# A change to a kernel

A Trainium2 kernel in Tile. Each change is traced through the code before it is run; then its result is given, and at the end why.

## The inputs

From the reference program:

~~~python
D_MODEL = 2048
BATCH = 1
SEQ = 512
DEPTH = 1
HEAD_DIM = 64
A_HEADS = 8
A_WIDTH = A_HEADS * HEAD_DIM
DILATED_PAIRS = ((128, 1), (512, 4), (2048, 16))
B_WIDTH = 512
CONV_WIDTH = 31
C_Q_HEADS = 16
C_KV_HEADS = 2
C_WIDTH = C_Q_HEADS * HEAD_DIM
C_WINDOW = 128
MIX_WIDTH = A_WIDTH + B_WIDTH + C_WIDTH
IN_WIDTHS = (A_WIDTH, A_WIDTH, A_WIDTH,
             B_WIDTH, B_WIDTH,
             C_WIDTH, C_KV_HEADS * HEAD_DIM, C_KV_HEADS * HEAD_DIM)
IN_WIDTH = sum(IN_WIDTHS)
D_FF = -(-(8 * D_MODEL) // (3 * 256)) * 256
BLOCK = 128
EPS = 1e-6
kernel_name = "hybrid_dilated_conformer_swa_sink_block"
_drawn_inputs = setup_inputs
def setup_inputs(seed: int = 0) -> dict:
    key = jax.random.key(seed)
    ks = jax.random.split(key, 17)
    f32 = jnp.float32
    nrm = lambda k, shp: jax.random.normal(k, shp, dtype=f32)
    return {
        "x": nrm(ks[0], (BATCH, SEQ, D_MODEL)),
        "norm1_g": 1.0 + 0.02 * nrm(ks[1], (DEPTH, D_MODEL)),
        "w_in": nrm(ks[2], (DEPTH, D_MODEL, IN_WIDTH)) * D_MODEL ** -0.5,
        "a_q_g": 1.0 + 0.02 * nrm(ks[3], (DEPTH, HEAD_DIM)),
        "a_k_g": 1.0 + 0.02 * nrm(ks[4], (DEPTH, HEAD_DIM)),
        "conv_w": nrm(ks[5], (DEPTH, CONV_WIDTH, B_WIDTH)) * CONV_WIDTH ** -0.5,
        "conv_b": 0.02 * nrm(ks[6], (DEPTH, B_WIDTH)),
        "conv_ln_g": 1.0 + 0.02 * nrm(ks[7], (DEPTH, B_WIDTH)),
        "conv_ln_b": 0.02 * nrm(ks[8], (DEPTH, B_WIDTH)),
        "c_q_g": 1.0 + 0.02 * nrm(ks[9], (DEPTH, HEAD_DIM)),
        "c_k_g": 1.0 + 0.02 * nrm(ks[10], (DEPTH, HEAD_DIM)),
        "c_sinks": 0.5 * nrm(ks[11], (DEPTH, C_Q_HEADS)),
        "w_out": nrm(ks[12], (DEPTH, MIX_WIDTH, D_MODEL)) * MIX_WIDTH ** -0.5,
        "norm2_g": 1.0 + 0.02 * nrm(ks[13], (DEPTH, D_MODEL)),
        "w_gate": nrm(ks[14], (DEPTH, D_MODEL, D_FF)) * D_MODEL ** -0.5,
        "w_up": nrm(ks[15], (DEPTH, D_MODEL, D_FF)) * D_MODEL ** -0.5,
        "w_down": nrm(ks[16], (DEPTH, D_FF, D_MODEL)) * D_FF ** -0.5,
    }
def setup_inputs(seed=0):
    import zlib
    import numpy as np
    out = dict(_drawn_inputs(seed))
    spreads = {}
    factors = {'norm1_g': 6.191,
     'a_q_g': 8.0,
     'a_k_g': 8.0,
     'conv_b': 17.287,
     'conv_ln_g': 35.366,
     'conv_ln_b': 36.42,
     'c_q_g': 8.0,
     'c_k_g': 8.0,
     'c_sinks': 200.0,
     'norm2_g': 12.438}
    for name, (base, spread) in spreads.items():
        noise = np.random.default_rng([zlib.crc32(name.encode()), seed]).standard_normal(out[name].shape)
        drawn = base * np.exp(spread * noise) if base else spread * noise
        out[name] = __import__('jax').numpy.asarray(drawn.astype(out[name].dtype))
    for name, factor in factors.items():
        out[name] = (out[name] * factor).astype(out[name].dtype)
    return out
~~~

## The kernel

This version passes the check below.

~~~python
from collections import defaultdict
from contextlib import ExitStack
import concourse.bass as bass
import concourse.tile as tile
from concourse import mybir
from concourse._compat import with_exitstack
from concourse.masks import make_identity
F32 = mybir.dt.float32
F32R = mybir.dt.float32r
I32 = mybir.dt.int32
AF = mybir.ActivationFunctionType
ALU = mybir.AluOpType
P = 128
T = 512
NT = T // P
D = 2048
KT = D // P
HD = 64
HALF = (slice(0, HD), slice(HD, 2 * HD))
EPS = 1e-6
BIG = -1.0e30
NF = 44
F_CHUNKS = [4, 8, 8, 8, 8, 8]
N_IN = 30
HEAD4 = 4
TAPS = 31
NB = 4
OUT_ORDER = (list(range(16)), [n + o for n in range(8) for o in (0, 8)])
TAP_TICKS = 1.3
SQ, VD, TD, EV = 3, 4, 2, 1
C_TICKS = (1, 6, 2, 2, 2, 2, 5, 1, 3)
A_TICKS = (0, 8, 2, 1, 3, 1, 3, 1, 2)
PROJ = ("bu0 bg0 bu1 bg1 cv ck cq0 bu2 cq3 cq1 cq5 bu3 cq2 bg2 cq7 "
        "bg3 ak2 cq4 ak0 av0 cq6 aq0 ak1 av1 aq1 av2 aq2 ak3 av3 aq3").split()
ROWS = "c0 c1 c2 c4 c5 c3 c7 b2 a0 c6 b1 b0 a1 b3 a2 a3".split()
N_SLOTS = 70
RAW_PLAIN = "22b sb 21 22a 11 sa 12".split()
RAW_DOWN = "21 22a 11 sa 12 22b sb".split()
RAW_BUFS = 7
RAW_EARLY = 5
SPLIT_BUFS = 3
X_AHEAD = 8
SPLIT_AHEAD = 2
ORDER = (5, 1, 7, 6, 2, 4, 3)
TH = T // 2
NJ = KT // 2
C_G1, C_G2, C_CW, C_CB, C_LG, C_LB, C_QK, C_SINK, C_ALL = 0, 16, 32, 156, 160, 164, 168, 172, 188
class Ticks:
    def __init__(self):
        self.now = 0
        self.due = defaultdict(list)
    def after(self, n, fn, *args):
        self.due[self.now + n].append((fn, args))
    def tick(self):
        for fn, args in self.due.pop(self.now, []):
            fn(*args)
        self.now += 1
    def drain(self):
        while self.due:
            self.tick()
class Heads(dict):
    def __init__(self, shared):
        super().__init__()
        self.shared = shared
    def __missing__(self, key):
        return self.shared[key]
@with_exitstack
def kernel_body(ctx: ExitStack, tc: tile.TileContext, xT, wi, wo, wgu, wd, cst_in, outT):
    nc = tc.nc
    cp = ctx.enter_context(tc.tile_pool(name="consts", bufs=1))
    wp = ctx.enter_context(tc.tile_pool(name="weights", bufs=1))
    sp = ctx.enter_context(tc.tile_pool(name="slots", bufs=N_SLOTS))
    ctx.enter_context(tc.manual_schedule())
    psum = {}
    def open_banks(**pools):
        if psum:
            psum.pop("stack").close()
        psum["stack"] = ctx.enter_context(ExitStack())
        for name, bufs in pools.items():
            psum[name] = psum["stack"].enter_context(
                tc.tile_pool(name=f"{name}{len(pools)}", bufs=bufs, space=bass.MemoryType.PSUM))
    open_banks(banks=8)
    ticks = Ticks()
    def slot(name, dt=F32, cols=T):
        return sp.tile([P, cols], dt, name=name, tag="s")
    def bank(name, cols=T):
        return psum["banks"].tile([P, cols], F32, name=name, tag="b")
    units = [wi[0][:, :T], wi[0][:, T:]] + [wi[u] for u in range(1, 2 * N_IN)]
    units += [wo[2 * n + half] for half in range(2) for n in OUT_ORDER[half]]
    f_at = [sum(F_CHUNKS[:c]) for c in range(len(F_CHUNKS))]
    entries, works = [], []
    sums = defaultdict(list)
    raws, held = {}, {}
    def take(buf, key, n=1024):
        assert buf not in held
        held[buf] = key
        raws[key] = (wp.tile([P, 1024], F32, name=f"w{key}", tag=f"raw{buf}", bufs=1), n)
        return raws[key][0]
    def drop(key):
        for buf in [b for b, k in held.items() if k == key]:
            held.pop(buf)
        return raws.pop(key)
    for u, unit in enumerate(units):
        entries.append((RAW_PLAIN[u % RAW_BUFS], u, unit))
        works.append((u, True, nc.vector if u < 2 * N_IN + 1 else nc.gpsimd))
    def group(p, m):
        w = {f"{i + 1}{k + 1}": wgu[4 * (2 * p + i) + 2 * m + k] for i in range(2) for k in range(2)}
        key = {n: (n, p, m) for n in ("11", "12", "21", "22", "s")}
        for n in ("21", "22", "11", "12"):
            entries.append((n + "ab"[m] if n == "22" else n, key[n], w[n]))
        u = len(works)
        def add(to, a, b, last=None):
            def go():
                if to == a:
                    out = raws[key[to]][0]
                else:
                    out = take("s" + "ab"[m], key[to])
                nc.gpsimd.tensor_add(out, raws[key[a]][0], raws[key[b]][0])
                if last:
                    drop(key[last])
            return go
        sums[u - 4].append(add("s", "21", "22"))
        sums[u - 3].append(add("21", "21", "11"))
        sums[u].append(add("s", "s", "11", "11"))
        sums[u + 2].append(add("s", "s", "12"))
        works.extend((key[n], last, None) for n, last in (
            ("s", False), ("11", False), ("21", True), ("s", False), ("12", True), ("22", True), ("s", True)))
    for p in range(NF // 2):
        for m in range(2):
            group(p, m)
    for c, nf in enumerate(F_CHUNKS):
        for n in range(KT):
            o = f_at[c] * P * D + n * P * nf * P
            unit = bass.AP(tensor=wd.tensor, offset=wd.offset + o, ap=[[nf * P, P], [1, nf * P]])
            entries.append((RAW_DOWN[(c * KT + n) % RAW_BUFS], ("d", c, n), unit))
            works.append((("d", c, n), True, nc.gpsimd))
    splits = {}
    at = {"entry": 0, "split": 0, "use": 0}
    def pump(limit):
        while at["entry"] < len(entries) and len(raws) < limit and entries[at["entry"]][0] not in held:
            buf, key, part = entries[at["entry"]]
            n = part.shape[-1]
            nc.sync.dma_start(take(buf, key, n)[:, :n], part)
            at["entry"] += 1
    def split_up_to(i):
        while at["split"] <= min(i, len(works) - 1):
            key, last, eng = works[at["split"]]
            t, n = drop(key) if last else raws[key]
            u = at["split"]
            hi = wp.tile([P, 1024], F32R, name=f"wh{u}", tag="hi", bufs=SPLIT_BUFS)
            lo = wp.tile([P, 1024], F32R, name=f"wl{u}", tag="lo", bufs=SPLIT_BUFS)
            if eng or "high" not in psum:
                eng = eng or nc.vector
                nc.scalar.copy(hi[:, :n], t[:, :n])
                eng.tensor_sub(lo[:, :n], t[:, :n], hi[:, :n].bitcast(F32))
            else:
                near = psum["high"].tile([P, 1024], F32R, name=f"wn{u}", tag="h")
                nc.scalar.copy(near, t)
                nc.scalar.copy(hi, t)
                nc.vector.tensor_sub(lo, t, near.bitcast(F32))
            splits[u] = (hi, lo)
            at["split"] += 1
    def sums_now():
        for fn in sums.pop(at["use"], ()):
            fn()
    def next_unit():
        sums_now()
        u = at["use"]
        at["use"] += 1
        split_up_to(u + SPLIT_AHEAD)
        pump(RAW_EARLY if u < 20 else RAW_BUFS)
        return splits.pop(u)
    def mm3(out, wh, wl, xh, xl, start, stop):
        nc.tensor.matmul(out, wh, xh, start=start, stop=False)
        nc.tensor.matmul(out, wh, xl, start=False, stop=False)
        nc.tensor.matmul(out, wl, xh, start=False, stop=stop)
    cst = cp.tile([P, C_ALL], F32, name="cst")
    nc.scalar.dma_start(cst, cst_in)
    xs = []
    def load_first(k):
        x = slot(f"x{k}")
        nc.sync.dma_start(x, xT[k])
        xs.append(x)
    for k in range(X_AHEAD):
        load_first(k)
        u = k if k < 2 else k // 2 + 1
        if u < RAW_EARLY and (k < 2 or k % 2 == 0):
            pump(u + 1)
    nhalf = cp.tile([P, 8], F32, name="nhalf")
    nc.vector.memset(nhalf, -0.5)
    early = cp.tile([P, 1], F32, name="early")
    nc.scalar.activation(early, nhalf[:, :1], AF.Square)
    ident = cp.tile([P, P], F32, name="ident")
    make_identity(nc, ident)
    ones = cp.tile([P, 1], F32, name="ones")
    nc.vector.memset(ones, 1.0)
    bones = cp.tile([P, 2], F32, name="bones")
    nc.vector.memset(bones, 0.0)
    nc.vector.memset(bones[0:HD, 0:1], 1.0)
    nc.vector.memset(bones[HD:P, 1:2], 1.0)
    def col(i):
        return cst[:, i:i + 1]
    def stat_rows(out, src, rhs):
        for i in range(NT):
            nc.tensor.matmul(out[:, i], src[:, i * P:(i + 1) * P], rhs, start=True, stop=True)
    def spread(src4, name, b=None):
        b = bank(name) if b is None else b
        for i in range(NT):
            nc.tensor.transpose(b[:, i * P:(i + 1) * P], src4[:, i:i + 1].to_broadcast([P, P]), ident)
        return b
    def small(name, cols=NT):
        return cp.tile([P, cols], F32, name=name, tag="small", bufs=24)
    mult_a = slot("mult_a")
    bias_a = slot("bias_a")
    bias_c = slot("bias_c", cols=2 * P)
    gqk = cp.tile([P, 2], F32, name="gqk")
    nsink = cp.tile([P, 16], F32, name="nsink")
    di = slot("di", I32)
    nc.gpsimd.iota(di, pattern=[[-1, T]], base=3 * P, channel_multiplier=1)
    di2 = slot("di2", I32)
    nc.gpsimd.iota(di2[:, :2 * P], pattern=[[-1, 2 * P]], base=P, channel_multiplier=1)
    def masks():
        df, m4, r = slot("df"), slot("m4", I32), slot("r")
        nc.vector.tensor_copy(df, di)
        nc.vector.tensor_single_scalar(m4, di, 3, op=ALU.bitwise_and)
        nc.vector.tensor_scalar(r, m4, 0.0, None, op0=ALU.is_equal)
        nc.vector.scalar_tensor_tensor(mult_a, df, 128.0, r, op0=ALU.is_le, op1=ALU.add)
        nc.vector.tensor_single_scalar(m4, di, 15, op=ALU.bitwise_and)
        nc.vector.tensor_scalar(r, m4, 0.0, None, op0=ALU.is_equal)
        nc.vector.tensor_add(mult_a, mult_a, r)
        nc.vector.scalar_tensor_tensor(mult_a, df, 0.0, mult_a, op0=ALU.is_ge, op1=ALU.mult)
        nc.vector.tensor_scalar(bias_a, mult_a, 0.0, BIG, op0=ALU.is_equal, op1=ALU.mult)
        nc.vector.tensor_copy(df[:, :2 * P], di2[:, :2 * P])
        nc.vector.tensor_scalar(r[:, :2 * P], df[:, :2 * P], 127.0, None, op0=ALU.is_le)
        nc.vector.scalar_tensor_tensor(r[:, :2 * P], df[:, :2 * P], 0.0, r[:, :2 * P], op0=ALU.is_ge, op1=ALU.mult)
        nc.vector.tensor_scalar(bias_c, r[:, :2 * P], 0.0, BIG, op0=ALU.is_equal, op1=ALU.mult)
        for i in range(2):
            nc.vector.scalar_tensor_tensor(gqk[:, i:i + 1], col(C_QK + 2 * i), 8.0, col(C_QK + 2 * i + 1),
                                           op0=ALU.mult, op1=ALU.mult)
        nc.vector.tensor_scalar(nsink, cst[:, C_SINK:C_SINK + 16], -1.0, None, op0=ALU.mult)
    h_hi, h_lo = [], []
    ssum = slot("ssum")
    def scaled(x, g, tag, k):
        hi, lo = slot(f"{tag}h{k}", F32R), slot(f"{tag}l{k}", F32R)
        nc.scalar.activation(hi, x, AF.Copy, scale=g)
        nc.vector.scalar_tensor_tensor(lo, x, g, hi.bitcast(F32), op0=ALU.mult, op1=ALU.subtract)
        return hi, lo
    def add_square(acc, x, k, tag):
        if k == 0:
            nc.scalar.activation(acc, x, AF.Square)
        else:
            sq = slot(f"{tag}{k}")
            nc.scalar.activation(sq, x, AF.Square)
            nc.vector.tensor_add(acc, acc, sq)
    def token_scale(acc, n, name, b=None):
        b = bank(name, NT) if b is None else b
        stat_rows(b[:, :, None], acc, ones)
        v, r = small(name + "v"), small(name + "r")
        nc.vector.tensor_scalar(v, b, 1.0 / n, EPS, op0=ALU.mult, op1=ALU.add)
        nc.gpsimd.tensor_tensor(r, v, nhalf[:, :NT], op=ALU.pow)
        return v, r
    g4 = [bank(f"in{j}") for j in range(HEAD4)]
    h_hl = {}
    for k in range(2):
        h_hl[k] = scaled(xs[k], col(C_G1 + k), "h", k)
        split_up_to(k)
    pump(RAW_EARLY)
    add_square(ssum, xs[0], 0, "sq")
    for k in range(KT):
        if k < 2 or k % 2 == 0:
            wh, wl = next_unit()
            o = 0
        if k + X_AHEAD < KT:
            load_first(k + X_AHEAD)
        if k + 2 < KT:
            h_hl[k + 2] = scaled(xs[k + 2], col(C_G1 + k + 2), "h", k + 2)
        if k + 1 < KT:
            add_square(ssum, xs[k + 1], k + 1, "sq")
        hi, lo = h_hl.pop(k)
        h_hi.append(hi)
        h_lo.append(lo)
        for j in range(HEAD4):
            mm3(g4[j], wh[:, o:o + P], wl[:, o:o + P], hi, lo, k == 0, k == KT - 1)
            o += P
    xs = None
    c64 = cp.tile([P, NT], F32, name="c64")
    r1b = slot("r1b")
    v1, r1 = token_scale(ssum, D, "n1")
    nc.vector.tensor_scalar(c64, v1, HD * EPS, None, op0=ALU.mult)
    masks()
    def project(name):
        b = bank(name)
        for half in range(2):
            wh, wl = next_unit()
            for kk in range(8):
                k = 8 * half + kk
                s = slice(kk * P, (kk + 1) * P)
                mm3(b, wh[:, s], wl[:, s], h_hi[k], h_lo[k], k == 0, k == KT - 1)
                if kk % 2 == 1:
                    ticks.tick()
        return b
    def spread_r1():
        b = spread(r1, "r1s")
        nc.scalar.copy(r1b, b)
    hconv, yconv = {}, {}
    def glu(j, bu, bg):
        t = slot(f"bg{j}")
        nc.vector.tensor_mul(t, bg, r1b)
        nc.scalar.activation(t, t, AF.Sigmoid)
        u = slot(f"bu{j}")
        nc.vector.tensor_mul(u, bu, r1b)
        nc.gpsimd.tensor_mul(u, u, t)
        hconv[j] = u
    def tap(j, i):
        w = TAPS - 1 - i
        c = col(C_CW + j * TAPS + w)
        if i == 0:
            yconv[j] = slot(f"y{j}")
            nc.vector.tensor_scalar(yconv[j], hconv[j], c, col(C_CB + j), op0=ALU.mult, op1=ALU.add)
        else:
            nc.vector.scalar_tensor_tensor(yconv[j][:, i:], hconv[j][:, :T - i], c, yconv[j][:, i:],
                                           op0=ALU.mult, op1=ALU.add)
        if i == TAPS - 1:
            hconv.pop(j)
    ln = {}
    def ln_sum():
        s = slot("lns")
        nc.vector.tensor_add(s, yconv[0], yconv[1])
        nc.vector.tensor_add(s, s, yconv[2])
        nc.vector.tensor_add(s, s, yconv[3])
        ln["s"] = s
    def ln_mean():
        b = bank("lnm", NT)
        stat_rows(b[:, :, None], ln.pop("s"), ones)
        ln["mu"] = small("mu")
        nc.vector.tensor_scalar(ln["mu"], b, 1.0 / 512, None, op0=ALU.mult)
    def ln_center():
        b = spread(ln["mu"], "mus")
        for j in range(NB):
            nc.vector.tensor_sub(yconv[j], yconv[j], b)
    def ln_square():
        ln["s"] = slot("lnv")
        for j in range(NB):
            add_square(ln["s"], yconv[j], j, "lq")
    def ln_var():
        ln["r"] = token_scale(ln.pop("s"), 512, "lv")[1]
    def ln_out(mix):
        b = spread(ln["r"], "lrs")
        for j in range(NB):
            nc.vector.tensor_mul(yconv[j], yconv[j], b)
        for j in range(NB):
            nc.scalar.activation(yconv[j], yconv[j], AF.Silu, bias=col(C_LB + j), scale=col(C_LG + j))
            mix[f"b{j}"] = yconv[j]
    def head_scales(b, name, then):
        raw = slot(name + "raw")
        nc.scalar.copy(raw, b)
        def flip():
            b2 = bank(name + "f")
            for i in range(NT):
                nc.tensor.transpose(b2[:, i * P:(i + 1) * P], raw[:, i * P:(i + 1) * P], ident)
            ticks.after(1, square, b2)
        def square(b2):
            sq = slot(name + "sq")
            nc.scalar.activation(sq, b2, AF.Square)
            ticks.after(1, total, sq)
        def total(sq):
            v = cp.tile([P, NT, 2], F32, name=name + "v", tag="hsv", bufs=3)
            nc.vector.tensor_reduce(v.rearrange("p a b -> p (a b)"), sq.rearrange("p (a b) -> p a b", b=HD),
                                    axis=mybir.AxisListType.X, op=ALU.add)
            nc.vector.tensor_add(v, v, c64[:, :, None].to_broadcast([P, NT, 2]))
            ticks.after(1, power, v)
        def power(v):
            r = cp.tile([P, NT, 2], F32, name=name + "r", tag="hsr", bufs=4)
            nc.gpsimd.tensor_tensor(r, v, nhalf.rearrange("p (a b) -> p a b", b=2), op=ALU.pow)
            then(r)
        ticks.after(SQ, flip)
        return raw
    def do_q(box, b, name):
        def then(r):
            box["rq"] = r
        raw = head_scales(b, name, then)
        box["q at"] = ticks.now + SQ + 4
        q = box["q"] = [slot(f"{name}{h}", F32R) for h in range(2)]
        def high():
            for h in range(2):
                nc.scalar.copy(q[h][HALF[h]], raw[HALF[h]])
            ticks.after(1, low)
        def low():
            for h in range(2):
                nc.vector.tensor_sub(q[h][HALF[1 - h]], raw[HALF[h]], q[h][HALF[h]].bitcast(F32))
        ticks.after(1, high)
    def do_k(box, b, name, gi):
        def then(r):
            ticks.after(2, widen, r)
        raw = head_scales(b, name, then)
        box["k at"] = ticks.now + SQ + TD + 10
        both = []
        def widen(r):
            wide = slot(name + "wide")
            nc.scalar.copy(wide.rearrange("p (a b c) -> p a b c", a=NT, b=2),
                           r[:, :, :, None].to_broadcast([P, NT, 2, HD]))
            ticks.after(1, flip, wide)
        def flip(wide):
            b2 = bank(name + "t")
            for i in range(NT):
                nc.tensor.transpose(b2[:, i * P:(i + 1) * P], wide[:, i * P:(i + 1) * P], ident)
            ticks.after(1, scale, b2)
        def scale(b2):
            for h in range(2):
                both.append(slot(f"{name}{h}"))
                nc.vector.scalar_tensor_tensor(both[h][HALF[h]], raw[HALF[h]], gqk[HALF[h], gi:gi + 1], b2[HALF[h]],
                                               op0=ALU.mult, op1=ALU.mult)
            ticks.after(1, twin)
        def twin():
            for h in range(2):
                nc.sync.dma_start(both[h][HALF[1 - h]], both[h][HALF[h]])
            ticks.after(TD, high)
        def high():
            box["k"] = [(slot(f"{name}h{h}", F32R), slot(f"{name}l{h}", F32R)) for h in range(2)]
            for h in range(2):
                nc.scalar.copy(box["k"][h][0], both[h])
            ticks.after(1, low)
        def low():
            for h, (hi, lo) in enumerate(box["k"]):
                nc.vector.tensor_sub(lo, both[h], hi.bitcast(F32))
    def do_v(box, b, name):
        vs = slot(name + "s")
        nc.vector.tensor_mul(vs, b, r1b)
        def flip():
            b2 = bank(name + "t")
            for i in range(NT):
                nc.tensor.transpose(b2[:, i * P:(i + 1) * P], vs[:, i * P:(i + 1) * P], ident)
            ticks.after(1, high, b2.rearrange("p (a b c) -> p a b c", a=NT, b=2))
        def high(src):
            box["v"] = [slot(f"{name}{h}", F32R).rearrange("p (a b c) -> p a b c", a=NT, b=2) for h in range(2)]
            for h in range(2):
                nc.scalar.copy(box["v"][h][:, :, h], src[:, :, h])
            ticks.after(1, low, src)
        def low(src):
            for h, v in enumerate(box["v"]):
                nc.vector.tensor_sub(v[:, :, 1 - h], src[:, :, h], v[:, :, h].bitcast(F32))
        box["v at"] = ticks.now + VD + 3
        ticks.after(VD, flip)
    UNITS = {
        "c": [[(0, 0, 128, 0), (1, 0, 256, 128)], [(2, 128, 256, 0), (3, 256, 256, 256)]],
        "a": [[(0, 0, 128, 0), (1, 0, 256, 128)], [(2, 0, 384, 0)], [(3, 0, 512, 0)]],
    }
    TBANKS = {
        "c": [[(0, 0, 1), (1, 1, 2)], [(2, 2, 3), (3, 3, 3)]],
        "a": [[(0, 0, 3)], [(1, 1, 3), (3, 3, 3)], [(2, 2, 3)]],
    }
    head_at = [0]
    def attention(kind, box, mix, mi, heads):
        ready, every, step, s1, sx, s2, fl, ev, we = C_TICKS if kind == "c" else A_TICKS
        name = mi
        us = UNITS[kind]
        mask = bias_c if kind == "c" else bias_a
        mw = mask.shape[-1]
        st = {}
        def head(h):
            es = {}
            d = cp.tile([P, 4, NT], F32, name=f"{name}d{h}", tag="soft", bufs=6)
            mx, nm, den, rd = (d[:, i] for i in range(4))
            banks = {}
            def scores(u):
                q = box["q"][h]
                kh, kl = box["k"][h]
                b = banks[u] = bank(f"{name}s{h}{u}")
                for i, k0, n, o in us[u]:
                    qs, ks = slice(i * P, (i + 1) * P), slice(k0, k0 + n)
                    nc.tensor.matmul(b[:, o:o + n], q[:, qs], kh[:, ks], start=True, stop=False)
                    nc.tensor.matmul(b[:, o:o + n], q[:, qs], kl[:, ks], start=False, stop=True)
            def top(u):
                b, rq = banks[u], box["rq"]
                s = slice(us[u][0][0], us[u][-1][0] + 1)
                for i, k0, n, o in reversed(us[u]):
                    nc.vector.tensor_tensor_reduce(b[:, o:o + n], b[:, o:o + n], mask[:, mw - n:],
                                                   op0=ALU.add, op1=ALU.max, scale=1.0, scalar=-3.0e38,
                                                   accum_out=mx[:, i:i + 1])
                nc.vector.scalar_tensor_tensor(nm[:, s], mx[:, s], -1.0, rq[:, s, h], op0=ALU.mult, op1=ALU.mult)
                if kind == "c":
                    nc.vector.tensor_scalar(nm[:, s], nm[:, s], nsink[:, heads[h]:heads[h] + 1], None, op0=ALU.min)
            def exps(u):
                b, rq = banks.pop(u), box["rq"]
                e = es[u] = slot(f"{name}e{h}{u}")
                s = slice(us[u][0][0], us[u][-1][0] + 1)
                for i, k0, n, o in us[u]:
                    acc = dict(accum_out=den[:, i:i + 1]) if kind == "c" else {}
                    nc.scalar.activation(e[:, o:o + n], b[:, o:o + n], AF.Exp, bias=nm[:, i:i + 1],
                                         scale=rq[:, i, h:h + 1], **acc)
                if kind == "c":
                    nc.scalar.activation(mx[:, s], nm[:, s], AF.Exp, bias=col(C_SINK + heads[h]))
            def norm(u):
                e = es[u]
                s = slice(us[u][0][0], us[u][-1][0] + 1)
                if kind == "c":
                    nc.vector.tensor_add(den[:, s], den[:, s], mx[:, s])
                else:
                    for i, k0, n, o in us[u]:
                        nc.vector.scalar_tensor_tensor(e[:, o:o + n], e[:, o:o + n], 1.0, mult_a[:, T - n:],
                                                       op0=ALU.mult, op1=ALU.mult, accum_out=den[:, i:i + 1])
                nc.vector.reciprocal(rd[:, s], den[:, s])
                for i, k0, n, o in us[u]:
                    nc.vector.tensor_scalar(e[:, o:o + n], e[:, o:o + n], rd[:, i:i + 1], None, op0=ALU.mult)
            ph, pl = {}, {}
            def block(i, j):
                for u, un in enumerate(us):
                    for ii, k0, n, o in un:
                        if ii == i:
                            f = o + j * P - k0
                            return es[u][:, f:f + P]
            def flip(t):
                b = bank(f"{name}t{h}{t}")
                o = 0
                for j, i0, i1 in TBANKS[kind][t]:
                    for i in range(i0, i1 + 1):
                        nc.tensor.transpose(b[:, o:o + P], block(i, j), ident)
                        o += P
                ticks.after(ev, high, t, b, o)
            def high(t, b, o):
                ph[t] = slot(f"{name}ph{h}{t}", F32R)
                nc.scalar.copy(ph[t][:, :o], b[:, :o])
                ticks.after(EV, low, t, b, o)
            def low(t, b, o):
                pl[t] = slot(f"{name}pl{h}{t}", F32R)
                nc.vector.tensor_sub(pl[t][:, :o], b[:, :o], ph[t][:, :o].bitcast(F32))
            def weigh():
                b = bank(f"{name}o{h}")
                vals = box["v"][h]
                first = True
                for t, tb in enumerate(TBANKS[kind]):
                    o = 0
                    for j, i0, i1 in tb:
                        n = (i1 + 1 - i0) * P
                        out = b[:, i0 * P:(i1 + 1) * P]
                        v = vals[:, j].rearrange("p a b -> p (a b)")
                        last = t == len(TBANKS[kind]) - 1 and j == tb[-1][0]
                        nc.tensor.matmul(out, v, ph[t][:, o:o + n], start=first, stop=False, skip_group_check=True)
                        nc.tensor.matmul(out, v, pl[t][:, o:o + n], start=False, stop=last, skip_group_check=True)
                        first = False
                        o += n
                ticks.after(1, out_high, b)
            def out_high(b):
                if h == 0:
                    st["mix"] = slot(f"mix_{mi}")
                nc.scalar.copy(st["mix"][HALF[h]], b[HALF[1 - h]])
                ticks.after(EV, out_rows, b)
            def out_rows(b):
                m = st["mix"]
                nc.vector.tensor_add(m[HALF[h]], m[HALF[h]], b[HALF[h]])
                if h == 1:
                    mix[mi] = m
                    if late:
                        ticks.after(1, split_mix, mi)
            at_v = (len(us) - 1) * step + s1 + sx + s2 + fl + len(TBANKS[kind]) - 1 + ev + EV + we
            t0 = max(ticks.now + ready, head_at[0], box["q at"] - s1, box["k at"], box["v at"] - at_v)
            head_at[0] = t0 + every
            t0 -= ticks.now
            for u in range(len(us)):
                tu = t0 + u * step
                ticks.after(tu, scores, u)
                ticks.after(tu + s1, top, u)
                ticks.after(tu + s1 + sx, exps, u)
                ticks.after(tu + s1 + sx + s2, norm, u)
            for t in range(len(TBANKS[kind])):
                ticks.after(t0 + (len(us) - 1) * step + s1 + sx + s2 + fl + t, flip, t)
            ticks.after(t0 + at_v, weigh)
        head(0)
        head(1)
    mix, late = {}, []
    m_hi, m_lo = {}, {}
    def split_mix(name):
        if name not in m_hi:
            m = mix.pop(name)
            hi, lo = slot(f"mh_{name}", F32R), slot(f"ml_{name}", F32R)
            nc.scalar.copy(hi, m)
            nc.vector.tensor_sub(lo, m, hi.bitcast(F32))
            m_hi[name], m_lo[name] = hi, lo
    ticks.after(1, spread_r1)
    ticks.after(2, glu, 0, g4[0], g4[1])
    ticks.after(2, glu, 1, g4[2], g4[3])
    g4 = None
    taps = [(j, i) for j in range(NB) for i in range(TAPS)]
    for n, (j, i) in enumerate(taps):
        ticks.after(3 + int(n * TAP_TICKS), tap, j, i)
    t_ln = 4 + int(len(taps) * TAP_TICKS)
    ticks.after(t_ln, ln_sum)
    ticks.after(t_ln + 2, ln_mean)
    ticks.after(t_ln + 4, ln_center)
    ticks.after(t_ln + 6, ln_square)
    ticks.after(t_ln + 9, ln_var)
    ticks.after(t_ln + 12, ln_out, mix)
    shared = {}
    boxes = {"c": shared}
    part = {}
    for name in PROJ[HEAD4:]:
        kind, what, j = name[0], name[1], name[2:]
        if name == PROJ[-1]:
            for n, row in enumerate(ROWS[:2]):
                ticks.after(4 + n, split_mix, row)
        b = project(name)
        if kind == "b":
            part[what + j] = b
            if what == "g":
                ticks.after(0, glu, int(j), part.pop("u" + j), part.pop("g" + j))
            continue
        if kind == "c":
            box = Heads(shared) if j else shared
        else:
            box = boxes.setdefault(j, {})
        if what == "k":
            do_k(box, b, name, 1 if kind == "c" else 0)
        elif what == "v":
            do_v(box, b, name)
        else:
            do_q(box, b, name)
        if what == "q":
            if kind == "a":
                boxes.pop(j)
            attention(kind, box, mix, kind + j, (int(j), int(j) + 8) if kind == "c" else None)
    b = box = boxes = shared = None
    x2 = {}
    ssum2 = slot("ssum2")
    xr = {}
    def load_x(i):
        if i < KT:
            n = OUT_ORDER[0][i]
            xr[n] = slot(f"xr{n}")
            nc.sync.dma_start(xr[n], xT[n])
    ops = {}
    x2d = {n: tc.dram_tile([P, T], F32, name=f"x2d{n}") for n in range(KT)}
    def halves(t):
        return t[:, :TH], t[:, TH:]
    def operand(q, j, src):
        t = ops[q, j] = slot(f"h{q}_{j}", F32R)
        hi, lo = halves(t)
        nc.scalar.copy(hi, src)
        nc.vector.tensor_sub(lo, src, hi.bitcast(F32))
    def h2_of(j):
        h = []
        for n in (j, j + NJ):
            t = slot(f"h2_{n}")
            nc.scalar.activation(t, x2.pop(n), AF.Copy, scale=col(C_G2 + n))
            h.append(t)
        (h11, h12), (h21, h22) = halves(h[0]), halves(h[1])
        ta, tb = slot(f"ta{j}"), slot(f"tb{j}")
        (n1, n3), (n2, n4) = halves(ta), halves(tb)
        nc.vector.tensor_sub(n1, h11, h12)
        nc.vector.tensor_sub(n3, h12, h22)
        nc.vector.tensor_sub(n2, n3, h11)
        nc.vector.tensor_add(n4, n2, h21)
        for q, src in ((5, n1), (1, h11), (7, n3), (6, n2), (2, h21), (4, n4), (3, h22)):
            operand(q, j, src)
    def residual(n, b, half):
        if half == 0:
            t = x2[n] = xr.pop(n)
            nc.vector.tensor_add(t, t, b)
            return
        t = x2[n]
        nc.vector.tensor_add(t, t, b)
        nc.sync.dma_start(x2d[n], t)
        add_square(ssum2, t, n, "sr")
        if n >= NJ:
            h2_of(n - NJ)
    def split_rows(k):
        for name in ROWS[k:k + 3]:
            if name in mix:
                split_mix(name)
    load_x(0)
    load_x(1)
    late.append(True)
    for half in range(2):
        for i, n in enumerate(OUT_ORDER[half]):
            if half == 1 and i == 2:
                ticks.drain()
                b = None
                open_banks(banks=4, high=2)
            b = bank(f"o{half}_{n}")
            wh, wl = next_unit()
            for kk in range(8):
                k = 8 * half + kk
                row = ROWS[k]
                while row not in m_hi and row not in mix:
                    ticks.tick()
                split_rows(k)
                s = slice(kk * P, (kk + 1) * P)
                mm3(b, wh[:, s], wl[:, s], m_hi[row], m_lo[row], kk == 0, kk == 7)
                if kk % 4 == 3 or i == 0:
                    ticks.tick()
            ticks.after(0, residual, n, b, half)
            if half == 0:
                load_x(i + 2)
        for row in ROWS[8 * half:8 * half + 8]:
            if half == 0:
                m_hi.pop(row), m_lo.pop(row)
    ticks.drain()
    m_hi = m_lo = r1b = mult_a = bias_a = bias_c = None
    r2b = cp.tile([P, 3 * TH], F32, name="r2b")
    R_12, R_21, R_1, R_2 = r2b[:, :T], r2b[:, TH:], r2b[:, :TH], r2b[:, TH:T]
    n2 = {}
    outs = [bank(f"out{i}") for i in range(4)]
    def norm2a():
        n2["r"] = token_scale(ssum2, D, "n2", outs[3][:, :NT])[1]
    def norm2b():
        b = spread(n2["r"], "r2s", outs[3])
        nc.scalar.copy(R_12, b)
        nc.scalar.copy(r2b[:, T:], b[:, :TH])
    ad = {f: tc.dram_tile([P, T], F32, name=f"ad{f}") for f in range(NF)}
    evacs = [[]]
    def evac():
        for fn, *args in evacs.pop(0) if evacs else ():
            fn(*args)
    def later(n, fn, *args):
        while len(evacs) <= n:
            evacs.append([])
        evacs[n].append((fn, *args))
    class Block:
        def __init__(self, p, m, gate):
            self.p, self.gate, self.name = p, gate, f"{'gu'[m]}{p}"
            self.banks = dict(zip((5, 1, 7, 6), outs if m == 0 else (outs[3], outs[1], outs[2], outs[0])))
            self.banks.update({3: self.banks[5], 4: self.banks[7], 2: self.banks[1]})
        def multiply(self, q, w, js):
            wh, wl = w
            b = self.banks[q]
            for j in js:
                x = ops[q, j]
                s = slice(j * P, (j + 1) * P)
                nc.tensor.matmul(b, wh[:, s], x, start=j == 0 and q in (5, 1, 6, 7), stop=False, skip_group_check=True)
                nc.tensor.matmul(b[:, TH:], wl[:, s], x[:, :TH], start=False, stop=j == NJ - 1, skip_group_check=True)
            if js[-1] == NJ - 1:
                later(0, self.done, q)
        def done(self, q):
            main, rest = halves(self.banks[q])
            add, sub = nc.vector.tensor_add, nc.vector.tensor_sub
            def both(out):
                nc.vector.tensor_reduce(out, self.banks[q].rearrange("p (a b) -> p b a", a=2),
                                        axis=mybir.AxisListType.X, op=ALU.add)
            if q == 1:
                self.u = slot(f"{self.name}u")
                self.u1, self.u2 = halves(self.u)
                both(self.u1)
            elif q == 7:
                self.l, self.r = slot(f"{self.name}l"), slot(f"{self.name}r")
                c22 = self.r[:, :TH]
                both(c22)
                for part in halves(self.banks[5]):
                    sub(c22, c22, part)
            elif q == 6:
                add(self.u2, self.u1, main)
                add(self.u2, self.u2, rest)
                c22 = self.r[:, :TH]
                nc.gpsimd.tensor_sub(c22, c22, self.u2)
            elif q == 2:
                both(self.r[:, TH:])
                nc.gpsimd.tensor_mul(self.r, self.r, self.gate.r if self.gate else R_21)
                if not self.gate:
                    self.finish(self.r)
            elif q == 4:
                c21 = self.l[:, TH:]
                sub(c21, main, self.u2)
                add(c21, c21, rest)
            elif q == 3:
                c12 = self.l[:, :TH]
                add(c12, main, self.u2)
                add(c12, c12, rest)
                self.u = self.u1 = self.u2 = None
                nc.gpsimd.tensor_mul(self.l, self.l, self.gate.l if self.gate else R_21)
                if not self.gate:
                    self.finish(self.l)
                else:
                    later(0, self.keep)
        def finish(self, t):
            later(0, nc.scalar.activation, t, t, AF.Silu)
            later(1, nc.gpsimd.tensor_mul, t, t, R_21)
        def keep(self):
            f = 2 * self.p
            (c12, c21), (c22, c11) = halves(self.l), halves(self.r)
            for (a, b), (one, two) in (((f, 0), (c11, c12)), ((f + 1, 0), (c21, c22))):
                nc.sync.dma_start(ad[a][:, :TH], one)
                nc.sync.dma_start(ad[a][:, TH:], two)
            self.l = self.r = self.gate = None
    raw_a, act = {}, {}
    def load_a(f):
        if f < NF:
            raw_a[f] = slot(f"a{f}")
            nc.sync.dma_start(raw_a[f], ad[f])
    def split_a(f):
        if f < NF:
            t = raw_a.pop(f)
            act[f] = (slot(f"ah{f}", F32R), slot(f"al{f}", F32R))
            nc.scalar.copy(act[f][0], t)
            nc.vector.tensor_sub(act[f][1], t, act[f][0].bitcast(F32))
    EARLY = 6
    for p in range(NF // 2):
        gate = None
        for m in range(2):
            blk = Block(p, m, gate)
            early_w = []
            for i, q in enumerate(ORDER):
                sums_now()
                evac()
                w = next_unit()
                if p == m == 0 and i < 2:
                    blk.multiply(q, w, range(EARLY))
                    early_w.append((q, w))
                    if i == 1:
                        for q, w in early_w:
                            blk.multiply(q, w, range(EARLY, NJ))
                else:
                    blk.multiply(q, w, range(NJ))
                if p == m == 0 and i == 2:
                    norm2b()
                if p == m == 0 and i == 1:
                    norm2a()
                if p == NF // 2 - 1 and m == 1:
                    for k in [k for k in ops if k[0] == q]:
                        ops.pop(k)
                    if i >= 2:
                        if i > 2:
                            for f in (2 * i - 6, 2 * i - 5):
                                split_a(f)
                        for f in (2 * i - 4, 2 * i - 3):
                            load_a(f)
            gate = blk
    blk = gate = None
    while evacs:
        evac()
    outs = None
    y = {}
    last_c = len(F_CHUNKS) - 1
    def load_x2(n):
        if n < KT:
            y[n] = slot(f"y{n}")
            nc.sync.dma_start(y[n], x2d[n])
    def add(c, n, b, cols=slice(0, T)):
        nc.vector.tensor_add(y[n][:, cols], y[n][:, cols], b[:, cols])
        if c == last_c:
            (nc.scalar if n == KT - 1 and cols.start == 0 else nc.sync).dma_start(outT[n][:, cols], y[n][:, cols])
    for c in range(len(F_CHUNKS)):
        fs = list(range(f_at[c], f_at[c] + F_CHUNKS[c]))
        for f in fs:
            if f not in act:
                if f not in raw_a:
                    load_a(f)
                split_a(f)
        following = list(range(fs[-1] + 1, fs[-1] + 1 + (F_CHUNKS[c + 1] if c < last_c else 0)))
        for n in range(KT):
            evac()
            if c == 0:
                load_x2(n)
            wh, wl = next_unit()
            for cols in ([slice(0, TH), slice(TH, T)] if c == last_c and n == KT - 1 else [slice(0, T)]):
                b = bank(f"d{c}_{n}_{cols.start}")
                for kk, f in enumerate(fs):
                    s = slice(kk * P, (kk + 1) * P)
                    hi, lo = act[f]
                    mm3(b[:, cols], wh[:, s], wl[:, s], hi[:, cols], lo[:, cols], kk == 0, kk == len(fs) - 1)
                if c == last_c and n == KT - 1:
                    add(c, n, b, cols)
                else:
                    later(0, add, c, n, b)
            if n % 2 == 1 and n // 2 < len(following):
                load_a(following[n // 2])
            if n % 2 == 1 and 0 < n // 2 <= len(following):
                split_a(following[n // 2 - 1])
        for f in fs:
            act.pop(f)
    while evacs:
        evac()
    ticks.drain()
def _layout(i):
    import numpy as np
    f = {k: np.asarray(v) for k, v in i.items()}
    x = f["x"][0]
    xT = np.ascontiguousarray(x.T).reshape(KT, P, T)
    w = f["w_in"][0].reshape(KT, P, -1)
    at = {"a": {"q": 0, "k": 512, "v": 1024}, "b": {"u": 1536, "g": 2048}, "c": {"k": 3584, "v": 3712}}
    tiles = []
    for name in PROJ:
        kind, what, j = name[0], name[1], int(name[2:] or 0)
        if kind + what == "cq":
            o = 2560 + HD * j
            tiles.append([*range(o, o + HD), *range(o + 8 * HD, o + 9 * HD)])
        else:
            o = at[kind][what] + P * j
            tiles.append(range(o, o + P))
    cols = np.concatenate([np.asarray(list(t)) for t in tiles])
    w = w[:, :, cols].reshape(KT, P, N_IN, P)
    head = w[:, :, :HEAD4].reshape(8, 2, P, HEAD4, P).transpose(0, 2, 1, 3, 4).reshape(8, P, 1024)
    rest = w[:, :, HEAD4:].reshape(2, 8, P, N_IN - HEAD4, P).transpose(3, 0, 2, 1, 4).reshape(-1, P, 1024)
    wi = np.concatenate([head, rest])
    rows = []
    for name in ROWS:
        kind, j = name[0], int(name[1:])
        if kind == "c":
            o = 1024 + HD * j
            rows += [*range(o, o + HD), *range(o + 8 * HD, o + 9 * HD)]
        else:
            o = (512 if kind == "b" else 0) + P * j
            rows += range(o, o + P)
    wo = f["w_out"][0][np.asarray(rows)].reshape(2, 8, P, KT, P)
    wo = np.ascontiguousarray(wo.transpose(3, 0, 2, 1, 4)).reshape(2 * KT, P, 1024)
    gu = [f[n][0].reshape(2, 8, P, NF, P).transpose(3, 0, 2, 1, 4) for n in ("w_gate", "w_up")]
    wgu = np.ascontiguousarray(np.stack(gu, axis=1)).reshape(4 * NF, P, 1024)
    wd, at = [], 0
    for n in F_CHUNKS:
        part = f["w_down"][0][at * P:(at + n) * P].reshape(n, P, KT, P)
        wd.append(part.transpose(2, 1, 0, 3).reshape(-1))
        at += n
    wd = np.concatenate(wd).reshape(NF * P, D)
    def per_channel(v, n):
        return v.reshape(n, P).T
    def per_dim(v):
        return np.tile(v, 2)[:, None]
    cst = np.concatenate([
        per_channel(f["norm1_g"][0], KT), per_channel(f["norm2_g"][0], KT),
        f["conv_w"][0].T.reshape(NB, P, TAPS).transpose(1, 0, 2).reshape(P, NB * TAPS),
        per_channel(f["conv_b"][0], NB), per_channel(f["conv_ln_g"][0], NB), per_channel(f["conv_ln_b"][0], NB),
        per_dim(f["a_q_g"][0]), per_dim(f["a_k_g"][0]), per_dim(f["c_q_g"][0]), per_dim(f["c_k_g"][0]),
        np.broadcast_to(f["c_sinks"][0], (P, 16)),
    ], axis=1)
    assert cst.shape == (P, C_ALL)
    return {"xT": xT, "wi": wi, "wo": wo, "wgu": wgu, "wd": wd, "cst": np.ascontiguousarray(cst)}
def kernel(**inputs):
    import numpy as np
    import concourse.bacc as bacc
    from concourse.bass_utils import run_bass_kernel_spmd
    arrays = {f"in_{n}": np.ascontiguousarray(a) for n, a in _layout(inputs).items()}
    nc = bacc.Bacc("TRN2", target_bir_lowering=False, num_devices=1)
    args = [nc.dram_tensor(n, a.shape, mybir.dt.from_np(a.dtype), kind="ExternalInput").ap()
            for n, a in arrays.items()]
    out = nc.dram_tensor("out_T", (KT, P, T), F32, kind="ExternalOutput").ap()
    with tile.TileContext(nc) as tc:
        kernel_body(tc, *args, out)
    r = run_bass_kernel_spmd(nc, [arrays], core_ids=[0])
    got = r.results[0]["out_T"].reshape(D, T)
    return np.ascontiguousarray(got.T).reshape(1, T, D)
~~~

## The check

Each version is built for the chip and then run in the instruction-level simulator with its race detector on. The run must end, and the outputs must be finite and agree with the reference within bounds. A version can fail by a data race, a semaphore race, a deadlock, NaN or inf, wrong values, a read of memory that it has not written, or a refusal by the build. The simulator fills memory that was never written with NaN and refuses most reads of bytes that still belong to an earlier tile. Tile gives a tile its slot at its first write; tiles of one tag take their slots in the order in which the code first writes them, while other ready work may be reordered; a deadlock over slots is found when the kernel is built.

## Change 1, to the kernel above

~~~diff
--- before.py
+++ after.py
@@ -33,7 +33,7 @@
 PROJ = ("bu0 bg0 bu1 bg1 cv ck cq0 bu2 cq3 cq1 cq5 bu3 cq2 bg2 cq7 "
         "bg3 ak2 cq4 ak0 av0 cq6 aq0 ak1 av1 aq1 av2 aq2 ak3 av3 aq3").split()
 ROWS = "c0 c1 c2 c4 c5 c3 c7 b2 a0 c6 b1 b0 a1 b3 a2 a3".split()
-N_SLOTS = 70
+N_SLOTS = 66
 RAW_PLAIN = "22b sb 21 22a 11 sa 12".split()
 RAW_DOWN = "21 22a 11 sa 12 22b sb".split()
 RAW_BUFS = 7
~~~

### Trace

1. The diff has one hunk: `N_SLOTS = 70` becomes `66`. It sets the `bufs` of pool `slots`, whose only tag is `"s"`, tiles `[P, T]` of 2 KiB per partition (bias_c is smaller but pads to the same slot). No PSUM bank, shape, index or written semaphore changes.

2. Space: SBUF use falls by 4 × 2 KiB per partition, so no space refusal can follow. Operands stay as they were, so the question is only whether 66 slots cover the tiles live at once.

3. When does a slot come free? `h_hi` and `h_lo` are never cleared from Python, yet 32 of those plus 56 `ops` would exceed 70. So a slot must return after the tile's last access, not when a name is dropped. Live means from first write to last access.

4. First loop, k=7: x8 to x15 are 8 tiles, h is 2 × 10 = 20, plus `ssum`, `di`, `di2` and a square. About 32, so this closes.

5. The gate/up phase: `ops` is 7 × 8 = 56; the gate keeps `l`, `r`; the running block has `u`, `l`, `r`. That is 61. The previous block's `keep` runs in the evac of i=1, before the new `u` is written by `done(1)` at i=2. This fits 66. In the down phase, act, raw_a and `y` (16) stay near 50.

6. Projection clock: each `project` ticks 8 times, and PROJ[4:] has 26 names. aq1 ends at tick 168, aq2 at 184, ak3 at 192, aq3 at 208. For a1, `box["q at"]` = 168+3+4 = 175, so head 0 has t0 = 174 and head 1 has 182. For a2, t0 = 190. `at_v` for kind a is 4+1+3+1+3+2+1+1+2 = 18, so a1 head 0 weighs at 192.

7. Live tiles at tick 190:
 - h 32 (aq3 still reads all), r1b 1 (av3 reads it), mult_a and bias_a 2: 35.
 - c0 to c7 mixes: the last c head starts at 143, so all 8 are done: 43. The b tiles 4 (`ln_out` at 177): 47. mix a0: 48.
 - a2: k 4 (since ak2), q 2 (tick 185), v 2: 56. a1: v 2: 58.
 - a1 head 0: ph 3, and pl 0 and 1: 63. a1 head 1: e of units 0 and 1 (ticks 186, 188): 65.

8. Tick 190 then writes two more. `exps(2)` of a1 head 1 (182+4+1+3 = 190) was queued at tick 168, so it goes first: 66. `low(2)` of head 0, queued at 189, wants `pl[2]`: 67. At 192 the `raw` of ak3 is written before that tick's `weigh`: 68. With 70 slots both fit; with 66, `pl[2]` finds none.

9. Can anything free a slot before `pl[2]` is written? `weigh` at 192 needs `pl[2]` and would free ph, pl and v[0]. The flips of head 1 that free its e tiles are at 194 and later, behind `weigh` on TensorE. a2's head 0 scores finish at 194, also behind it. h is last read by aq3's matmuls, later still. `tc.manual_schedule()` suggests each engine keeps the written order, and the Trainium skill's TensorE page states that MATMULs start and complete in program order. So every release lies behind `weigh`, which lies behind `pl[2]`, which lies behind a release. The cycle closes.

10. Could reordering escape? It would need TensorE flips of head 1 moved past `weigh`'s matmuls. The internals of manual scheduling are not printed; this is the remaining doubt.

11. A second tight place: `h2_of(6)` during i=14 of half 1. Ops 42, m 16, x2[7] and x2[15] 2, `ssum2` 1, two h2 tiles, ta, tb: 65. The operands lift this to 69 at (4) and (3), with some h2 and ta/tb releases between. This too exceeds 66. Here, however, i=15's weights are already split, since `SPLIT_AHEAD` is 2, and its bank is free, so TensorE can run ahead and release m tiles. This one may only stall.

12. Weighing: races are not opened by a smaller pool, since a reused slot waits for release, and values do not change. The tick 190 shortage comes first, rests on a count of 67 to 68 against 66, and has no release independent of the stalled write. The forecast is a slot deadlock found at build; a count wrong by two, or freer reordering, would be the route to a pass.

Verdict before the run: it deadlocks (chance of passing: 14 in 100).

### Result

The version deadlocked.

~~~text
DeadlockException: Deadlock detected!
Tile w52_2850 (needed by I-2851, InstDMACopy from kernel.py::143) is waiting for a slot of tag 'raw22a' of pool 'weights' (bufs=1); all of that tag's slots are held by w45_2377.
Tile c4pl01_2819 (needed by I-2820, InstTensorTensor from kernel.py::526) is waiting for a slot of tag 's' of pool 'slots' (bufs=66); all of that tag's slots are held by ak00_2758, ak01_2760, ak0h0_2809, ak0h1_2811, ak2h0_2538, ak2h1_2540, ak2l0_2539, ak2l1_2541, av00_2815, av01_2816, bias_a_113, bias_c_114, bu3_2170, c4e10_2701, c4e11_2737, c4ph01_2798, ckh0_870, ckh1_872, ckl0_871, ckl1_873, cv0_686, cv1_687, hh0_126, hh10_351, hh11_370, hh12_395, hh13_414, hh14_439, hh15_458, hh1_134, hh2_155, hh3_182, hh4_209, hh5_230, hh6_257, hh7_278, hh8_305, hh9_326, hl0_127, hl10_352, hl11_371, hl12_3 [cut]
If the tiles on a line above must be live at the same time, raise bufs= for their tag or give some of them another tag.
  line 933, in kernel: with tile.TileContext(nc) as tc:
~~~

## Why change 1 failed

Another version passed the same check. Against the failing version:

~~~diff
--- before.py
+++ after.py
@@ -33,7 +33,7 @@
 PROJ = ("bu0 bg0 bu1 bg1 cv ck cq0 bu2 cq3 cq1 cq5 bu3 cq2 bg2 cq7 "
         "bg3 ak2 cq4 ak0 av0 cq6 aq0 ak1 av1 aq1 av2 aq2 ak3 av3 aq3").split()
 ROWS = "c0 c1 c2 c4 c5 c3 c7 b2 a0 c6 b1 b0 a1 b3 a2 a3".split()
-N_SLOTS = 66
+N_SLOTS = 75
 RAW_PLAIN = "22b sb 21 22a 11 sa 12".split()
 RAW_DOWN = "21 22a 11 sa 12 22b sb".split()
 RAW_BUFS = 7
~~~

`N_SLOTS = 66` leaves tag `"s"` too few slots while c4's head 0 awaits `weigh`.

By the tick arithmetic, cq4 ends at 112, so head 0 starts at 117: `low(1)` is due at 133 and `weigh` at 136. Tick 133 first runs `high` for ak0 and av0, four new tiles, then `low(1)`.

Live before c4pl01: h 32; r1b, mult_a, bias_a, bias_c 4; ck 4, cv 2; ak2 4; ak0 4; av0 2; bu3 1; y0 to y3 4; finished c mixes 6; c4e10 and c4e11 2; c4ph00, c4pl00, c4ph01 3. Sum 68.

c4ph00 and c4pl00 are absent from the holders: likely `weigh`'s t=0 matmuls ran early and gave av0 their slots, leaving exactly 66 held. c4pl01 then waits. `weigh`'s last matmul needs it; head 1's flips, which free c4e10 and c4e11, are written after `weigh`. The taps on bu3 and ak0's `low` follow the stalled subtraction on VectorE. The raw22a line is likely backlog from this.

The deciding rule, that each tag's slots are taken in code order and that a wait for a slot which never comes free is a deadlock found at the build, comes from the check's text and the message. `N_SLOTS = 75` cures it: even with nothing freed early, c4pl01 makes 69 and ak0l0 70, which the passing 70 holds too.

On a chip. The build stops while the instructions are being ordered, so no program exists and nothing reaches a chip.

The trace in hindsight. The mechanism was right, but the place was wrong: the stall comes at c4's `low(1)`, tick 133, not a1's `pl[2]` at 190. Step 9's cycle idea decided the forecast.

Step 7, "the last c head starts at 143": cq6 gives 141 and 147.

Step 9, "every release lies behind `weigh`, which lies behind `pl[2]`": `weigh`'s t=0 and t=1 matmuls need only `ph` and `pl` of those banks, so up to four slots could free first. Thus tick 190 need not stall (not run).

Step 12, "The tick 190 shortage comes first": tick 133 does.

Step 10, "It would need TensorE flips of head 1 moved past `weigh`'s matmuls": those first matmuls of `weigh` release slots with no such move. Its doubt about reordering is settled: it did not rescue the build. Steps 9 and 10 rested on unseen scheduling. Step 11's 69 stays under 75.

To carry over. When a shared tag's `bufs` is cut, count live tiles at every tick where several helpers write new tiles, from the earliest projections on, and subtract what the consumer's first matmuls can release before the waiting tile is needed.
